# A change to a kernel

A Trainium2 kernel in Tile. Each change is traced through the code before it is run; then its result is given, and at the end why.

## The inputs

From the reference program:

~~~python
D_MODEL = 1024
BATCH = 1
SEQ = 128
DEPTH = 2
DEC_BATCH = 1
DEC_SEQ = 1024
PAST_LEN = 128
GRID_W = 64
HEAD_DIM = 64
NA_WIDTH = D_MODEL // 4
NA_HEADS = NA_WIDTH // HEAD_DIM
NA_WIN_R = 8
NA_WIN_C = 16
MLA_WIDTH = D_MODEL // 2
MLA_V = 64
MLA_HEADS = MLA_WIDTH // MLA_V
MLA_NOPE = 64
MLA_ROPE = 32
MLA_Q_RANK = 3 * D_MODEL // 8
MLA_KV_RANK = D_MODEL // 4
SGU_WIDTH = D_MODEL // 4
SGU_GROUPS = 4
SGU_CHUNK = 128
D_FF = 11 * D_MODEL // 4
CONV_W = 3
ROPE_THETA = 10000.0
EPS = 1e-6
Q_BLOCK = 128
NEG_INF = -1e30
NA_SCALE = HEAD_DIM ** -0.5
MLA_SCALE = (MLA_NOPE + MLA_ROPE) ** -0.5
PROJ_SIZES = (NA_WIDTH, NA_WIDTH, NA_WIDTH, MLA_Q_RANK, MLA_KV_RANK, MLA_ROPE, 2 * SGU_WIDTH)
IN_WIDTH = sum(PROJ_SIZES)
kernel_name = 'hybrid_na_mla_sgu_diffusion_step'
~~~

The reference program's inputs, by name, type and shape:

~~~text
x_prompt: float32 [1, 128, 1024]
x_sample: float32 [1, 1024, 1024]
cache_na_k: float32 [1, 2, 128, 4, 64]
cache_na_v: float32 [1, 2, 128, 4, 64]
cache_mla_ckv: float32 [1, 2, 128, 256]
cache_mla_krope: float32 [1, 2, 128, 32]
c: float32 [1, 1024]
c_ctx: float32 [1024]
w_mod: float32 [2, 1024, 6144]
b_mod: float32 [2, 6144]
g_mix: float32 [2, 1024]
w_in: float32 [2, 1024, 1952]
na_rpb: float32 [2, 4, 15, 31]
g_cq: float32 [2, 384]
w_uq: float32 [2, 384, 768]
g_ckv: float32 [2, 256]
w_ukv: float32 [2, 256, 1024]
g_sgu: float32 [2, 256]
w_sgu: float32 [2, 4, 128, 128]
b_sgu: float32 [2, 4, 128]
w_out: float32 [2, 1024, 1024]
g_ffn: float32 [2, 1024]
w_ffn_in: float32 [2, 1024, 5632]
ffn_conv_w: float32 [2, 3, 5632]
ffn_conv_b: float32 [2, 5632]
w_ffn_out: float32 [2, 2816, 1024]
g_final: float32 [1024]
~~~

## The kernel

This version passes the check below. Parts that the changes do not touch are left out, as marked.

~~~python
from contextlib import ExitStack
import numpy as np
import concourse.bass as bass
import concourse.tile as tile
from concourse import mybir
from concourse._compat import with_exitstack
F32 = mybir.dt.float32
F32R = mybir.dt.float32r
I32 = mybir.dt.int32
BF16 = mybir.dt.bfloat16
AF = mybir.ActivationFunctionType
ALU = mybir.AluOpType
AX = mybir.AxisListType
PSUM = bass.MemoryType.PSUM
DRAM = bass.MemoryType.DRAM
L = 2
D = 1024
T = 1152
G = 384
EPS = 1e-6
NEG = -1e30
NA_SCALE = 0.125
MLA_SCALE = float(np.float32(96.0) ** np.float32(-0.5))
FF = 22
# ... lines 25 to 33 stand in the diff
NS = 3
V_GM, V_GF, V_GCQ, V_GCKV, V_CB, V_CW, V_BM, V_GFIN = 0, 8, 16, 19, 21, 65, 197, 245
NVEC = 253
def wtiles(c):
    n = 8 * CHUNKS[c]
    per = 8 if c == LAST else {2: 8, 3: 6}[CHUNKS[c]]
# ... lines 40 to 51 left out
class WeightStream:
# ... lines 53 to 58 left out
    def _load(self, j):
        while len(self.loaded) <= j and len(self.loaded) < len(self.e):
            ap, n, kind = self.e[len(self.loaded)]
            raw = self.K.wr.tile([128, 1024], F32, tag="wraw", name="wraw")
            self.K.nc.sync.dma_start(out=raw[:, 0:n], in_=ap)
            self.loaded.append(raw)
    def _split(self, j):
        if j in self.split or j >= len(self.e) or self.e[j][2] == "raw":
            return
        self._load(j)
# ... lines 69 to 74 left out
        self.K.hilo(hl[0], hl[1], self.loaded[j][:, 0:n], pool=True)
        self.split[j] = hl
    def next(self):
        j = self.i
        self.i += 1
        self._load(j + 1)
# ... lines 81 to 83 left out
        self._load(j + 2)
        raw = self.loaded[j]
        self.loaded[j] = None
        return self.split.pop(j, None), raw
class Feat:
# ... lines 89 to 91 left out
    def _unit(self, g, k, p):
# ... lines 93 to 95 left out
        return self.s[u // 3][:, (u % 3) * G:(u % 3 + 1) * G]
    def h(self, k, g):
        return self._unit(g, k, 0)
    def l(self, k, g):
        return self._unit(g, k, 1)
class Wide:
    def __init__(self, hh, hl):
        self.hh, self.hl = hh, hl
    def h(self, k, g):
        return self.hh[k][:, g * G:(g + 1) * G]
    def l(self, k, g):
        return self.hl[k][:, g * G:(g + 1) * G]
class Kern:
    def __init__(self, ctx, tc, io):
        self.ctx, self.tc, self.nc, self.io = ctx, tc, tc.nc, io
        P = lambda name, bufs, **kw: ctx.enter_context(tc.tile_pool(name=name, bufs=bufs, **kw))
        self.cp = P("cst", 1)
# ... lines 113 to 116 left out
        self.ptp = P("pt", 2)
        self.tmp_p = P("tmp", 3)
        self.sq_p = P("sq", 2)
        self.st_p = P("st", 6)
        self.dp = P("dr", 1, space=DRAM)
# ... lines 122 to 124 left out
    def slot(self, name, dt=F32):
        return self.sp.tile([128, T], dt, tag="s", name=name)
    def tmp(self, name="tmp", dt=F32):
        return self.tmp_p.tile([128, 512], dt, tag="tmp", name=name)
    def sqt(self):
        return self.sq_p.tile([128, G], F32, tag="sq", name="sq")
    def st(self, name):
        return self.st_p.tile([128, 32], F32, tag="st", name=name)
# ... lines 133 to 139 stand in the diff
        last = len(order) - 1
        for i, k in enumerate(order):
            mm(ps, wh(k), xh(k), start=(i == 0), stop=False)
            mm(ps, wh(k), xl(k), start=False, stop=False)
# ... lines 144 to 151 stand in the diff
        self.imask = c[:, C_IM:C_IM + 10]
        self.ones = c[:, C_ON:C_ON + 3]
        self.zero = c[:, C_ON + 3:C_ON + 4]
        self.vec = [self.cp.tile([128, NVEC], F32, name=f"vec{l}") for l in range(L)]
        self.mod = [self.cp.tile([128, 48, 2], F32, name=f"mod{l}") for l in range(L)]
        self.mpart = self.cp.tile([128, 48, 2], F32, name="mpart")
        self.a1 = [self.cp.tile([128, 8, 2], F32, name=f"a1_{l}") for l in range(L)]
        self.a2 = [self.cp.tile([128, 8, 2], F32, name=f"a2_{l}") for l in range(L)]
        self.junk = self.cp.tile([128, 1024], BF16, name="junk")
# ... lines 161 to 167 stand in the diff
        for i in range(2):
            t = self.ptp.tile([128, 1024], F32, tag="pt", name="sc")
            nc.scalar.dma_start(out=t, in_=bass.AP(tensor=cc.tensor, offset=cc[i].offset, ap=[[0, 128], [1, 1024]]))
            nc.scalar.activation(out=t, in_=t, func=AF.Silu)
            self.sc.append(t)
    def mod_tile(self, l, t, conds=(0, 1), raw=None):
        nc = self.nc
        if raw is None:
            raw = self.wm.tile([128, 1024], F32, tag="wm", name="wm")
            nc.sync.dma_start(out=raw, in_=self.io["wmodT"][l, t])
        for c in conds:
            i = nc.vector.scalar_tensor_tensor(
                out=self.junk[:, 0:1024], in0=raw, scalar=1.0, in1=self.sc[c], op0=ALU.mult, op1=ALU.mult,
                accum_out=self.mpart[:, t, c:c + 1])
        return i
    def mod_finish(self, l, c0, c1, conds=(0, 1)):
        nc = self.nc
        s = slice(8 * c0, 8 * c1)
        for c in conds:
            nc.vector.tensor_tensor(out=self.mod[l][:, s, c], in0=self.mpart[:, s, c],
                                    in1=self.vec[l][:, V_BM + 8 * c0:V_BM + 8 * c1], op=ALU.add)
            for chunk, a, gcol in ((1, self.a1[l], V_GM), (4, self.a2[l], V_GF)):
                if c0 <= chunk < c1:
                    nc.vector.scalar_tensor_tensor(
                        out=a[:, :, c], in0=self.mod[l][:, 8 * chunk:8 * chunk + 8, c], scalar=1.0,
                        in1=self.vec[l][:, gcol:gcol + 8], op0=ALU.add, op1=ALU.mult)
    def m(self, l, chunk, k, cond):
        return self.mod[l][:, 8 * chunk + k, cond:cond + 1]
    @staticmethod
    def segs(g):
        return [(0, 128, 1), (128, 384, 0)] if g == 0 else [(g * G, (g + 1) * G, 0)]
    def rsqrt(self, ps, n):
        nc = self.nc
        v, y, t = self.st("rv")[:, 0:n], self.st("ry")[:, 0:n], self.st("rt")[:, 0:n]
        nc.vector.tensor_scalar(out=v, in0=ps, scalar1=EPS, scalar2=None, op0=ALU.add)
        nc.vector.tensor_scalar(out=y.bitcast(I32), in0=v.bitcast(I32), scalar1=1, scalar2=None,
                                op0=ALU.logical_shift_right)
        nc.vector.tensor_scalar(out=y.bitcast(I32), in0=y.bitcast(I32), scalar1=-1.0,
                                scalar2=float(0x5F3759DF), op0=ALU.mult, op1=ALU.add)
        for _ in range(3):
            nc.vector.tensor_tensor(out=t, in0=y, in1=y, op=ALU.mult)
# ... lines 209 to 227 stand in the diff
            t = self.sqt()
            sq(t)
            (eng or nc.gpsimd).tensor_tensor(out=self.srcs[g][0], in0=self.srcs[g][0], in1=t, op=ALU.add)
    def stats(self, srcs, onecol, ps):
        for j in range(3):
            for i, s in enumerate(srcs):
                self.nc.tensor.matmul(ps[:, j:j + 1], s[:, j * 128:(j + 1) * 128], self.ones[:, onecol:onecol + 1],
                                      start=(i == 0), stop=(i == len(srcs) - 1))
    def bcast(self, ps, y):
# ... lines 237 to 247 stand in the diff
        return self.pT.tile([128, 512], F32, tag="T", name=name)
    def obank(self, name):
        return self.pO.tile([128, 512], F32, tag="O", name=name)
    def anybank(self, name):
        self.nb += 1
        return self.sbank(name) if self.nb % 2 else self.bank(name)
    def norm_group(self, x, l, a, shc, g, f, R=None):
# ... lines 255 to 271 stand in the diff
                 lambda k: f.h(k, g), lambda k: f.l(k, g), n, order)
    def xw(self, ps, f, t, W, w, n=8):
        o = slice((t % 3) * 128, (t % 3 + 1) * 128)
        self.mm3(ps, lambda k: f.h(k, t // 3)[:, o], lambda k: f.l(k, t // 3)[:, o],
                 lambda k: W[0](k), lambda k: W[1](k), n)
    def proj(self, W, f, n=8, w=128, order=(0, 1, 2)):
        for g in order:
            ps = self.bank("pj")[:, 0:G]
            self.wx(ps, W, f, g, n, w)
            yield g, slice(g * G, (g + 1) * G), ps
    def tok_weights(self, kper, w):
        his, los = [], []
        for k0 in range(0, 8, kper):
# ... lines 285 to 291 stand in the diff
        return f(his), f(los)
    def mixer(self, l, box):
        f, norm = box.pop()
        odram = self.dp.tile([4, 128, T], F32, name=f"odram{l}")
        mix = self.sgu(l, f, odram, (1, 2, 0) if l == 0 else (0, 1, 2), norm)
        norm = None
        cq, ckv, sums = self.latents(l, f)
# ... lines 299 to 301 left out
        sums = None
# ... lines 303 to 308 left out
    def sgu(self, l, f, odram, order, norm):
        nc, io = self.nc, self.io
# ... lines 311 to 315 left out
                out=misc[64 * h:64 * h + 64, 512:768].rearrange("p (a b) -> p a b", b=128),
                in_=bass.AP(tensor=bs.tensor, offset=bs[l, h].offset, ap=[[0, 64], [256, 2], [1, 128]]))
        gs = io["gsgu"]
        nc.scalar.dma_start(out=misc[:, 768:1024],
                            in_=bass.AP(tensor=gs.tensor, offset=gs[l].offset, ap=[[0, 128], [1, 256]]))
# ... lines 321 to 342 stand in the diff
            va = vg[t // 3][:, (t % 3) * 256:(t % 3) * 256 + 256]
            nc.scalar.activation(out=va, in_=ps[:, 0:256], func=AF.Gelu_apprx_tanh)
            sq = self.tmp("vsq")
            nc.scalar.activation(out=sq[:, 0:256], in_=va, func=AF.Square, accum_out=ss[:, t:t + 1])
            if t == 0:
                nc.vector.tensor_copy(self.krtok[:, 0, :], ps[:, 256:288])
                nc.gpsimd.dma_start(out=io["nkr"][l], in_=self.krtok[:, 0, :])
            else:
                r = self.tmp("kr")
                nc.vector.tensor_tensor(out=r[:, 0:64], in0=ps[:, 256:320], in1=tabk[:, (t - 1) * 64:t * 64],
# ... lines 353 to 359 stand in the diff
        def mix():
            oc = [self.slot("oc") for _ in range(2)]
            vt = lambda t: vg[t // 3][:, (t % 3) * 256:(t % 3) * 256 + 256]
            for t in range(9):
                nc.vector.scalar_tensor_tensor(out=vt(t), in0=vt(t), scalar=y[:, t:t + 1], in1=misc[:, 768:1024],
                                               op0=ALU.mult, op1=ALU.mult)
            for t0 in range(0, 9, 3):
                for gp in range(2):
                    ps = self.bank("mx")
# ... lines 369 to 373 left out
                    mt = self.tmp("mt")
                    b = misc[:, 512 + gp * 128:512 + gp * 128 + 128].unsqueeze(1).to_broadcast([128, 3, 128])
                    r3 = lambda a: a[:, 0:G].rearrange("p (t x) -> p t x", x=128)
                    nc.vector.tensor_tensor(out=r3(mt), in0=r3(ps), in1=b, op=ALU.add)
                    cs = slice(t0 * 128, (t0 + 3) * 128)
                    nc.gpsimd.tensor_tensor(out=oc[gp][:, cs], in0=mt[:, 0:G], in1=u[gp][:, cs], op=ALU.mult)
# ... lines 380 to 382 left out
    def latents(self, l, f):
        nc = self.nc
        raws, sums = [], []
        for n in (3, 2):
            s = self.slot("ssum")
            for i in range(n):
                W, _ = self.W.next()
                r = self.slot("lat")
                for g, cs, ps in self.proj(W, f):
                    nc.vector.tensor_copy(r[:, cs], ps)
                    if i == 0:
                        nc.scalar.activation(out=s[:, cs], in_=r[:, cs], func=AF.Square)
                    else:
                        t = self.tmp("lsq")
                        nc.scalar.activation(out=t[:, 0:G], in_=r[:, cs], func=AF.Square)
                        nc.gpsimd.tensor_tensor(out=s[:, cs], in0=s[:, cs], in1=t[:, 0:G], op=ALU.add)
                raws.append(r)
                if l == 0:
                    self.mod_some(0, KN["ml"])
            sums.append(s)
        return raws[:3], raws[3:], sums
    def lat_norm(self, l, cq, ckv, sums):
        nc, vec = self.nc, self.vec[l]
        for g in range(3):
            cs = slice(g * G, (g + 1) * G)
            for raws, onecol, gcol, bank in ((ckv, 2, V_GCKV, self.obank), (cq, 1, V_GCQ, self.sbank)):
                R = self.rstd([sums[onecol - 1][:, cs]], onecol, bank("R"))
                for k, r in enumerate(raws):
                    nc.vector.scalar_tensor_tensor(out=r[:, cs], in0=r[:, cs], scalar=vec[:, gcol + k:gcol + k + 1],
                                                   in1=R, op0=ALU.mult, op1=ALU.mult)
        for k in range(2):
            nc.sync.dma_start(out=self.io["nckv"][l, k], in_=ckv[k][:, 0:128])
    def emit_T(self, u, i):
# ... lines 416 to 418 left out
        Tt = self.bank("T")
        for b, (s, pc) in enumerate(blocks):
            nc.tensor.transpose(Tt[:, b * 128:(b + 1) * 128], u["P"][s][:, pc:pc + 128], self.I)
        if i % 2 == 0:
            u["pt"] = self.ptp.tile([128, 1024], F32, tag="pt", name="PT")
        PT = u["pt"][:, (i % 2) * 512:(i % 2) * 512 + n]
        (nc.scalar.copy if u["cp"][i] == "A" else nc.vector.tensor_copy)(PT, Tt[:, 0:n])
        u["PT"][i] = PT
    def emit_PV(self, u, i):
# ... lines 428 to 431 left out
        PT = u["PT"].pop(i)
        for w, c0, n, o0, grp in u["pv"][i]:
            u["nop"][grp] += 1
            nc.tensor.matmul(u["O"][64 * grp:64 * grp + 64, o0:o0 + n], w, PT[:, c0:c0 + n],
                             start=(u["nop"][grp] == 1), stop=(u["nop"][grp] == u["tot"][grp]))
    def emit_fin(self, u):
        nc = self.nc
        O = u["O"]
        r = self.st("rr")
        nc.vector.reciprocal(r[:, 0:2], u["sm"][:, 0:2])
        for s in range(2):
            nc.tensor.matmul(O[64 * s:64 * s + 64, 256:384], r[:, s:s + 1].to_broadcast([128, 64]), self.I,
                             start=True, stop=True)
        c = self.tmp("cb")
        nc.scalar.copy(c[0:64, 0:256], O[64:128, 0:256])
        nc.vector.tensor_tensor(out=c[0:64, 0:256], in0=O[0:64, 0:256], in1=c[0:64, 0:256], op=ALU.add)
        d = u.get("dst")
        d = c[0:64, 256:512] if d is None else d
        for s in range(2):
            cs = slice(s * 128, s * 128 + 128)
            nc.vector.tensor_tensor(out=d[:, cs], in0=c[0:64, cs], in1=O[64 * s:64 * s + 64, 256:384], op=ALU.mult)
        if "dma" in u:
            nc.sync.dma_start(out=u["dma"], in_=d)
    def run_units(self, units):
        prev = None
        for u in units + [None]:
            nb = len(prev["tb"]) if prev else 0
            done_t = done_pv = 0
            def step(upto):
                nonlocal done_t, done_pv
                while done_pv < upto:
                    while done_t < min(done_pv + 4, nb):
# ... lines 464 to 467 left out
            if u:
                u["tot"] = [0, 0]
                for b in u["pv"]:
                    for *_, grp in b:
# ... lines 472 to 477 left out
            if prev:
                self.emit_fin(prev)
                for fn in prev.get("after", ()):
                    fn()
            prev = u
    def na(self, l, f, odram, mla):
        nc, io = self.nc, self.io
        units = []
        raw = {}
        for nm in ("q", "k"):
            for i in range(2):
                W, _ = self.W.next()
                r = raw[nm, i] = self.slot(nm + "raw")
                for g, cs, ps in self.proj(W, f):
                    if nm == "k":
                        nc.vector.tensor_copy(r[:, cs], ps)
                    else:
                        nc.scalar.mul(r[:, cs], ps, -NA_SCALE)
                if l == 0:
                    self.mod_some(0, KN["mq"])
                if (nm, i) in KN["early"]:
                    for z in KN["early"][nm, i]:
                        mla[z]()
                if nm == "k":
                    nc.sync.dma_start(out=io["nk"][l, i], in_=r[:, 0:128])
        r = None
        kso = self.slot("kso", F32R)
        ksv = kso[:, 0:512].rearrange("p (h x) -> p h x", x=128)
        st = {}
        def head(h):
            i, hh = h // 2, h % 2
            ck = self.tmp("ck")
            nc.scalar.dma_start(out=ck[:, 0:128], in_=io["cak"][l, i])
            rows = slice(64 * hh, 64 * hh + 64)
            QH, QL, KS = self.slot("QH", F32R), self.slot("QL", F32R), self.slot("KS", F32R)
            q, k = raw["q", i][rows, :], raw["k", i][rows, :]
            if hh:
                raw["q", i] = raw["k", i] = None
            for o in (0, 64):
                nc.scalar.copy(QH[o:o + 64, :], q)
            for o in (0, 64):
                e = nc.gpsimd if o else nc.vector
                e.tensor_tensor(out=QL[o:o + 64, :], in0=q, in1=QH[64 * hh:64 * hh + 64, :].bitcast(F32),
                                op=ALU.subtract)
            other = slice(64 - 64 * hh, 128 - 64 * hh)
            for dst_h, dst_l, src in ((KS[rows, 128:T], KS[other, 128:T], k[:, 128:T]),
                                      (KS[rows, 0:128], KS[other, 0:128], ck[rows, 0:128]),
                                      (ksv[rows, h, :], ksv[other, h, :], k[:, 0:128])):
                nc.scalar.copy(dst_h, src)
                nc.gpsimd.tensor_tensor(out=dst_l, in0=src, in1=dst_h.bitcast(F32), op=ALU.subtract)
            st[h] = (QH, QL, KS)
# ... lines 529 to 536 stand in the diff
            for j in range(2):
                ps = self.pT.tile([128, 512], F32, tag="T", name="bp")
                nc.tensor.matmul(ps[:, 0:448], self.Perm, Tr[:, j * 448:(j + 1) * 448], start=True, stop=True)
                nc.vector.tensor_tensor(out=BE[:, j * 448:(j + 1) * 448].rearrange("p (r c) -> p r c", c=64),
                                        in0=ps[:, 0:448].rearrange("p (r c) -> p r c", c=64),
                                        in1=self.cmask.unsqueeze(1).to_broadcast([128, 7, 64]), op=ALU.add)
            nc.gpsimd.memset(BI[:, 0:128], 0.0)
            nc.gpsimd.tensor_tensor(out=BI[:, 128:768].rearrange("p (r c) -> p r c", c=64),
                                    in0=BE[:, 128:768].rearrange("p (r c) -> p r c", c=64),
                                    in1=self.imask.unsqueeze(2).to_broadcast([128, 10, 64]), op=ALU.add)
            st["b", h] = (BE, BI)
        def S(h, j, u, s):
            QH, QL, KS = st[h]
            BE, BI = st["b", h]
            a = min(max(2 * j - 4, 0), 8) if j in (0, 1, 6, 7) else 2 * j - 4
            inner = 2 <= j <= 5
            nk = 5 if inner else 4
            p0, p1 = self.sbank("S"), self.sbank("S")
            base = KS[:, 0:1]
            c0 = 128 + a * 64
            kseg = bass.AP(tensor=KS.tensor, offset=base.offset, ap=[list(KS.ap[0]), [c0, 2], [1, 128]])
            qs = slice(128 + 128 * j, 256 + 128 * j)
            n1 = (nk - 1) * 128
            o = p0[:, 0:256].rearrange("p (a b) -> p a b", b=128)
            for i, Q in enumerate((QH, QL)):
                nc.tensor.matmul(o, Q[:, qs], kseg, start=(i == 0), stop=(i == 1))
            for i, Q in enumerate((QH, QL)):
                nc.tensor.matmul(p1[:, 0:n1], Q[:, qs], KS[:, c0 + 128:c0 + nk * 128], start=(i == 0), stop=(i == 1))
            P = self.slot("P")
            mx = self.st("mx")
# ... lines 567 to 572 left out
            for i, (src, b, o, n) in enumerate(parts):
                nc.vector.tensor_tensor_reduce(out=P[:, o:o + n], in0=src, in1=b, op0=ALU.add, op1=ALU.min, scale=1.0,
                                               scalar=(mx[:, i - 1:i] if i else 3e38), accum_out=mx[:, i:i + 1])
            if s == 0:
                u["sm"] = self.st("sm")
            n = 128 + nk * 128
            nc.scalar.activation(out=P[:, 0:n], in_=P[:, 0:n], func=AF.Exp, bias=mx[:, i:i + 1], scale=-1.0,
# ... lines 580 to 582 left out
        bias(0)
        Wv = [self.W.next()[0] for _ in range(2)]
        Wv = [lambda k, p=p, Wv=Wv: Wv[k // 4][p][:, k % 4 * 256:k % 4 * 256 + 256] for p in range(2)]
        V = [self.slot("V") for _ in range(3)]
        vt = lambda kt: V[kt // 4][:, (kt % 4) * 256:(kt % 4) * 256 + 256]
        nc.scalar.dma_start(out=vt(0), in_=io["cav"][l])
        for t in range(9):
            ps = self.bank("pva")[:, 0:256]
            self.xw(ps, f, t, Wv, 256)
            nc.scalar.copy(vt(t or 9), ps)
            if l == 0:
                self.mod_some(0, KN["mva"])
            if t == 0:
                nc.sync.dma_start(out=io["nv"][l], in_=vt(9))
# ... lines 597 to 621 left out
        def ctx_half(i):
            ps = self.pT.tile([128, 512], F32, tag="T", name="cS")
            for hh in range(2):
                QH, QL, _ = st[2 * i + hh]
# ... lines 626 to 654 left out
    def ctx_pv(self, n, V):
# ... lines 656 to 661 left out
        PT = self.tmp("cPT")
        nc.scalar.copy(PT[:, 0:w], Tt[:, 0:w])
        O = self.obank("cO")
        at = lambda j, o: O[64 * (j % 2):64 * (j % 2) + 64, o + (j // 2) * 128:o + (j // 2) * 128 + 128]
# ... lines 666 to 672 left out
    def mla(self, l, cq, ckv):
        nc, io = self.nc, self.io
        lo, hi = slice(0, 64), slice(64, 128)
# ... lines 676 to 724 left out
        def vprep():
            C1 = m["C1"]
            W, raw = self.W.next()
# ... lines 728 to 742 left out
    def mla_run(self, l, m):
        nc, io = self.nc, self.io
        lo, hi = slice(0, 64), slice(64, 128)
# ... lines 746 to 758 left out
        def kprep(pr):
            W, raw = self.W.next()
            ps = self.pT.tile([128, 512], F32, tag="T", name="ko")
# ... lines 762 to 775 left out
        def qprep(h):
            W, _ = self.W.next()
            QH, QL = self.slot("mqh", F32R), self.slot("mql", F32R)
# ... lines 779 to 787 left out
        def S(h, j, u, s):
            if s == 0 and u.get("pre"):
                u["pre"]()
            QH, QL = qs[h]
# ... lines 792 to 795 left out
            for b in range(3):
                o = self.sbank("S")[:, 0:G]
                cs = slice(b * G, (b + 1) * G)
# ... lines 799 to 808 left out
        def ctx_att(half):
            ps = self.pT.tile([128, 512], F32, tag="T", name="cS")
# ... lines 811 to 813 left out
            self.ctx_pv(4, lambda j: vown[:, (half * 4 + j) * 64:(half * 4 + j + 1) * 64])
            for j in range(2):
                nc.scalar.copy(ob[half * 2 + j][:, 0:128], self.ctx_o[:, j * 128:(j + 1) * 128])
        units = []
        for h in range(8):
            for p in range(4):
# ... lines 820 to 825 left out
                u = {"S": lambda u, s, h=h, p=p: S(h, 2 * p + s, u, s), "tb": tb, "pv": pv, "P": {}, "PT": {},
                     "cp": CP_MLA, "h": h, "p": p}
# ... lines 828 to 850 left out
    def out_proj(self, l, ob, odram):
        nc, io = self.nc, self.io
# ... lines 853 to 861 left out
        order = [0, 1, 6, 7, 2, 3, 4, 5]
        for k in order:
            oh[k], ol[k] = self.slot("oh", F32R), self.slot("ol", F32R)
            self.hilo(oh[k], ol[k], o[k])
            o[k] = None
        for i in range(4):
            ob[i] = None
        x = []
        for k in range(8):
# ... lines 871 to 877 stand in the diff
            self.wx(p, W, of, g, order=order)
            self.resid(x[m], p, l, 2, m, g)
            self.sq_add(m, x[m], g)
            while todo and todo[0][0] <= m and todo[0][1] <= g:
                todo.pop(0)[2]()
        todo = []
        for m in range(6):
            W, _ = self.W.next()
            for g in range(3):
                blk(m, W, g)
        W6, W7 = self.W.next()[0], self.W.next()[0]
        f = Feat(self)
        for g in range(3):
            blk(6, W6, g)
            blk(7, W7, g)
            todo.append((6, g + 1, lambda g=g: self.norm_group(x, l, self.a2[l], 3, g, f)))
        todo.pop(0)[2]()
        return x, [f]
    def resid(self, x, ps, l, chunk, m, g):
        for c0, c1, cond in self.segs(g):
            self.nc.vector.scalar_tensor_tensor(out=x[:, c0:c1], in0=ps[:, c0 - g * G:c1 - g * G],
                                                scalar=self.m(l, chunk, m, cond), in1=x[:, c0:c1],
                                                op0=ALU.mult, op1=ALU.add)
    def conv(self, l, ps, prev, ft, acc, g):
        nc, vec = self.nc, self.vec[l]
        w = lambda i: vec[:, V_CW + 44 * i + ft:V_CW + 44 * i + ft + 1]
        c = g * G
        nc.scalar.activation(out=acc[:, c:c + G], in_=ps[:, 0:G], func=AF.Identity, scale=w(1),
                             bias=vec[:, V_CB + ft:V_CB + ft + 1])
        def tap(i, p, s, d, n):
            nc.vector.scalar_tensor_tensor(out=acc[:, d:d + n], in0=p[:, s:s + n], scalar=w(i), in1=acc[:, d:d + n],
                                           op0=ALU.mult, op1=ALU.add)
        for a, b in ((0, 128), (128, G)) if g == 0 else ((0, G),):
            tap(0, ps, a, c + a + 1, b - a - 1)
            tap(2, ps, a + 1, c + a, b - a - 1)
        if g:
            tap(0, prev, G - 1, c, 1)
            tap(2, ps, 0, c - 1, 1)
    def ffn(self, l, x, box):
        nc = self.nc
        f = box.pop()
# ... lines 919 to 922 left out
        for op in SCHED:
            if op[0] == "in":
                i = op[1]
                Ws, accs, last = [None] * 2, [None] * 2, [None] * 2
                todo = [(j, g) for g in range(3) for j in range(2)] if i == 0 else \
                    [(j, g) for j in range(2) for g in range(3)]
                for j, g in todo:
                    ft = i + FF * j
                    if g == 0:
                        Ws[j], _ = self.W.next()
                        accs[j] = self.slot("acc")
                    ps = self.bank("f") if j else self.sbank("f")
                    self.wx(ps[:, 0:G], Ws[j], f, g)
                    self.conv(l, ps, last[j], ft, accs[j], g)
                    last[j] = ps
                ga, va = accs
                nc.scalar.activation(out=ga, in_=ga, func=AF.Silu)
                nc.gpsimd.tensor_tensor(out=ga, in0=ga, in1=va, op=ALU.mult)
                ah, al = self.slot("ah", F32R), self.slot("al", F32R)
                self.hilo(ah, al, ga, pool=True)
                acts[i] = (ah, al)
                if l + 1 < L:
                  with self.tc.issue_after(self.last_norm.ins):
                    while mt < 48 and mt * 22 < 48 * (i + 1):
                        self.mod_tile(l + 1, mt)
# ... lines 948 to 953 left out
            per, _ = wtiles(ci)
            af = Wide(*zip(*[acts.pop(f0 + k) for k in range(n)]))
            def blk(m, g, Ws):
                ps = self.anybank("o")
                un = lambda p: lambda k: Ws[(m * n + k) // per][p][:, (m * n + k) % per * 128:((m * n + k) % per + 1) * 128]
                self.mm3(ps[:, 0:G], un(0), un(1), lambda k: af.h(k, g), lambda k: af.l(k, g), n)
                self.resid(x[m], ps, l, 5, m, g)
            Ws = []
            if ci < LAST:
                for m in range(8):
                    if (m + 1) * n > len(Ws) * per:
                        Ws.append(self.W.next()[0])
                    for g in range(3):
                        blk(m, g, Ws)
            else:
# ... lines 969 to 975 stand in the diff
                    else:
                        self.final_group(x, g)
                for g in range(3):
                    for m in range(8):
                        blk(m, g, Ws)
                        self.sq_add(m, x[m], g)
# ... lines 982 to 989 left out
    def final_group(self, x, g):
        nc = self.nc
        R = self.rstd(self.srcs.pop(g), 0, self.obank("R"))
        cs = slice(g * G, (g + 1) * G)
        for k in range(8):
            if k % 3 == 0:
                y = self.slot("yt")
            t = y[:, k % 3 * G:(k % 3 + 1) * G]
            nc.vector.scalar_tensor_tensor(out=t, in0=x[k][:, cs], scalar=self.vec[0][:, V_GFIN + k:V_GFIN + k + 1],
                                           in1=R, op0=ALU.mult, op1=ALU.mult)
            nc.sync.dma_start(out=self.io["yT"][k, :, cs], in_=t)
    def weights(self):
        io = self.io
# ... lines 1003 to 1005 left out
        for l in range(L):
            f = io["win_f"][l]
            e += [(f[0], 1024, "hl"), (f[1], 1024, "hl")]
            for k0 in range(0, 8, 3):
                n = (min(8, k0 + 3) - k0) * 320
                e.append((io["win_v"][l, :, k0 * 320:k0 * 320 + n], n, "raw"))
# ... lines 1012 to 1014 left out
            for h in range(8):
                if h == 0:
                    e.append((io["wv"][l], 1024, "hl"))
                if h % 2 == 0:
                    e.append((io["wk"][l, h // 2], 256, "hl"))
# ... lines 1020 to 1022 left out
            for op in SCHED:
# ... lines 1024 to 1026 left out
                per, nt = wtiles(op[1])
                w = per * 128
                for _ in range(nt):
# ... lines 1030 to 1033 left out
    def mod_some(self, l, n):
        for _ in range(n):
            if self.mt < 48:
                r = self.slot("wmraw")[:, 0:1024]
                self.nc.sync.dma_start(out=r, in_=self.io["wmodT"][l, self.mt])
                self.mod_tile(l, self.mt, raw=r)
                self.mt += 1
                if self.mt == 48:
                    self.mod_finish(l, 2, 6)
    def run(self):
        nc, io = self.nc, self.io
        self.nb = 0
        self.constants()
        self.W = WeightStream(self, self.weights())
# ... lines 1048 to 1056 stand in the diff
                ps = self.sbank("ccb")
                cs = slice(j * 512, (j + 1) * 512)
                nc.tensor.matmul(ps, self.I[0:1, 0:1].to_broadcast([1, 128]), row[c][0:1, cs], start=True, stop=True)
                nc.scalar.activation(out=self.sc[c][:, cs], in_=ps, func=AF.Silu)
        row = None
        x = [self.slot("x") for _ in range(8)]
        def load_x(g):
# ... lines 1064 to 1117 stand in the diff
            x, f = self.mixer(l, f)
            f = self.ffn(l, x, f)
@with_exitstack
def hybrid_step(ctx, tc, io):
    k = Kern(ctx, tc, io)
    k.run()
# ... lines 1124 to 1130 left out
    S = np.concatenate([-sr, sr, -sc, sc], 1).astype(np.float32)
    return C, S
_SWAP = np.array(list(range(8, 16)) + list(range(0, 8)) + list(range(24, 32)) + list(range(16, 24)))
def _ktiles(w):
    K, N = w.shape
    return np.ascontiguousarray(w.reshape(K // 128, 128, N).transpose(1, 0, 2))
def _cols(v):
    return np.ascontiguousarray(v.reshape(-1, 128).T)
def _layout(a):
    d = {}
    xcat = np.concatenate([a["x_prompt"][0], a["x_sample"][0]], 0)
    d["xT"] = xcat.T.reshape(8, 128, T)
    d["wmodT"] = a["w_mod"].transpose(0, 2, 1).reshape(L, 48, 128, 1024)
    d["cc"] = np.stack([a["c"][0], a["c_ctx"]])
    d["ccT"] = d["cc"].reshape(2, 8, 128).transpose(2, 1, 0).reshape(128, 16)
    d["wsc"] = a["w_mod"][0][:, 1024:2048].reshape(8, 128, 1024)
    d["vecs"] = np.stack([np.concatenate(
# ... lines 1148 to 1160 left out
    wuq, wk, wvv, wo, wfi, wfo = [], [], [], [], [], []
    for l in range(L):
# ... lines 1163 to 1168 left out
        wk.append(np.stack([_ktiles(kv[:, 2 * p:2 * p + 2, 0:64].reshape(256, 128)).reshape(128, 256)
# ... lines 1170 to 1176 left out
        for ci, n in enumerate(CHUNKS):
            per, nt = wtiles(ci)
# ... lines 1179 to 1193 left out
    cst = np.zeros((128, NCST), np.float32)
# ... lines 1195 to 1202 left out
    ri = np.arange(10)
# ... lines 1204 to 1207 left out
    C, S = _rope_tables()
# ... lines 1209 to 1217 left out
def kernel(**inputs):
# ... lines 1219 to 1222 left out
    io = {k: nc.dram_tensor(k, v.shape, F32, kind="ExternalInput").ap() for k, v in arrays.items()}
    for k, s in _OUTS.items():
        io[k] = nc.dram_tensor(k, s, F32, kind="ExternalOutput").ap()
# ... lines 1226 to 1229 left out
    nk = r["nk"].reshape(L, 4, 64, 128).transpose(0, 3, 1, 2)
# ... lines 1231 to 1238 left out
~~~

## The check

Each version is built for the chip and then run in the instruction-level simulator with its race detector on. The run must end, and the outputs must be finite and agree with the reference within bounds. A version can fail by a data race, a semaphore race, a deadlock, NaN or inf, wrong values, a read of memory that it has not written, or a refusal by the build. The simulator fills memory that was never written with NaN and refuses most reads of bytes that still belong to an earlier tile. Tile gives a tile its slot at its first write; tiles of one tag take their slots in the order in which the code first writes them, while other ready work may be reordered; a deadlock over slots is found when the kernel is built. The race detector takes semaphore waits and drains, with what follows from them, as order. Queue order serves between TensorE's matmuls and transposes, except in the row-tile case below; on another engine it does not order a compute instruction's write after an earlier compute instruction's read, whatever the distance. It also counts as data races, when nothing orders them, two engines on one PSUM bank and 32-partition quadrant, reads included; two matmuls from different row tiles of one tiling mode into one bank and quadrant; and two Pool instructions in which different Q7 cores both read or both write the same 16 partitions, the cores being counted from each operand's start partition. A wait on an engine's compute instruction covers its earlier compute instructions. Most reads of SBUF or PSUM bytes last written under another tensor's name are refused, padding included.

## Change 1, to the kernel above

~~~diff
--- before.py
+++ after.py
@@ -25,9 +25,9 @@
 CHUNKS = [2, 2, 3, 3, 3, 3, 3, 3]
 LAST = len(CHUNKS) - 1
 AHEAD = 1
-KN = dict(mv=[2] * 9, ml=3, mq=0, mva=0, early={}, kvp=(1, 1), qp=(1, 1, 1),
+KN = dict(twp=False, wj=2, vj=(0, 0, 9), rk=1, sd={}, wk=4, ri=0, se=lambda nc, k, n: nc.gpsimd if k == 4 else nc.vector, xat=3, mv=[1] * 9, ml=2, mq=2, mva=1, early={}, kvp=(1, 1), qp=(1, 1, 1),
           after={0: "h1 b1", 1: "kv", 2: "q", 4: "h2 b2", 7: "c0 d0 d1", 8: "h3 b3 kk", 9: "kr", 12: "v", 14: "begin", 15: "c1"})
-SH_ACT, LO_DVE = (0, 2, 4, 6), (3,)
+LO_DVE = (0, 2, 4, 6)
 CP_NA, CP_MLA = "AVA", "AAAAA"
 C_I, C_P, C_CM, C_IM, C_ON = 0, 128, 256, 320, 330
 NCST = 334
@@ -133,7 +133,9 @@
     def hilo(self, hi, lo, src, pool=False):
         self.nc.scalar.copy(hi, src)
         e = self.nc.gpsimd if pool else self.nc.vector
-        e.tensor_tensor(out=lo, in0=src, in1=hi.bitcast(F32), op=ALU.subtract)
+        i = e.tensor_tensor(out=lo, in0=src, in1=hi.bitcast(F32), op=ALU.subtract)
+        if pool:
+            self.last_pool = i
     def mm3(self, ps, wh, wl, xh, xl, n, order=None):
         order = order or list(range(n))
         mm = self.nc.tensor.matmul
@@ -144,8 +146,7 @@
             mm(ps, wl(k), xh(k), start=False, stop=(i == last))
     def constants(self):
         nc, io = self.nc, self.io
-        c = self.cp.tile([128, NCST], F32, name="cst")
-        nc.sync.dma_start(out=c, in_=io["cst"])
+        c = self.cst = self.cp.tile([128, NCST], F32, name="cst")
         self.I = c[:, C_I:C_I + 128]
         self.Perm = c[:, C_P:C_P + 128]
         self.cmask = c[:, C_CM:C_CM + 64]
@@ -161,7 +162,7 @@
         self.krtok = self.cp.tile([128, 9, 32], F32, name="krtok")
     def constants2(self):
         for l in range(L):
-            self.nc.scalar.dma_start(out=self.vec[l], in_=self.io["vecs"][l])
+            self.nc.sync.dma_start(out=self.vec[l], in_=self.io["vecs"][l])
     def load_cond(self):
         nc, cc = self.nc, self.io["cc"]
         self.sc = []
@@ -209,19 +210,21 @@
             nc.vector.scalar_tensor_tensor(out=t, in0=t, scalar=-0.5, in1=v, op0=ALU.mult, op1=ALU.mult)
             self.last_rs = nc.vector.scalar_tensor_tensor(out=y, in0=t, scalar=1.5, in1=y, op0=ALU.add, op1=ALU.mult)
         return y
-    def sq_begin(self, late=None):
-        self.sumsq, self.late, self.srcs = self.slot("sumsq"), late, {}
-        self.sqx = self.slot("sqx") if late is not None else None
+    def sq_begin(self, direct):
+        self.sumsq, self.direct, self.srcs = self.slot("sumsq"), direct, {}
+        self.sqn, self.sqx = 0, None
     def sq_add(self, k, x, g, eng=None):
         nc = self.nc
         cs = slice(g * G, (g + 1) * G)
         sq = lambda o: nc.scalar.activation(out=o, in_=x[:, cs], func=AF.Square)
-        direct = (5, 6, 7) if g == self.late else ()
         if k == 0:
             self.srcs[g] = [self.sumsq[:, cs]]
             sq(self.srcs[g][0])
-        elif k in direct:
-            o = self.sqx[:, (k - 5) * G:(k - 4) * G]
+        elif k in self.direct.get(g, ()):
+            if self.sqn % 3 == 0:
+                self.sqx = self.slot("sqx")
+            o = self.sqx[:, self.sqn % 3 * G:self.sqn % 3 * G + G]
+            self.sqn += 1
             sq(o)
             self.srcs[g].append(o)
         else:
@@ -237,11 +240,12 @@
         for i in range(3):
             self.nc.tensor.matmul(ps[:, i * 128:(i + 1) * 128], y[:, i:i + 1].to_broadcast([128, 128]),
                                   self.I, start=True, stop=True)
-    def rstd(self, srcs, onecol, bank):
+    def rstd(self, srcs, onecol, bank, bcast=True):
         self.stats(srcs, onecol, bank[:, 384:387])
         y = self.rsqrt(bank[:, 384:387], 3)
-        self.bcast(bank, y)
-        return bank[:, 0:G]
+        if bcast:
+            self.bcast(bank, y)
+        return bank[:, 0:G] if bcast else (bank, y)
     def sbank(self, name):
         return self.pS.tile([128, 512], F32, tag="S", name=name)
     def bank(self, name):
@@ -255,17 +259,24 @@
         nc = self.nc
         R = self.rstd(self.srcs.pop(g), 0, self.obank("R")) if R is None else R
         for k in range(8):
-            t = self.tmp("nt")
+            t = self.tmp("nt")[:, 0:G]
+            hi, lo = f.h(k, g), f.l(k, g)
+            fused = k in LO_DVE
+            if not fused:
+                i = nc.vector.tensor_tensor(out=t, in0=x[k][:, g * G:(g + 1) * G], in1=R, op=ALU.mult)
             for c0, c1, cond in self.segs(g):
                 o = slice(c0 - g * G, c1 - g * G)
-                i = nc.vector.scalar_tensor_tensor(out=t[:, o], in0=x[k][:, c0:c1], scalar=a[:, k, cond:cond + 1],
-                                                   in1=R[:, o], op0=ALU.mult, op1=ALU.mult)
-                sh = self.m(l, shc, k, cond)
-                if k in SH_ACT:
-                    nc.scalar.activation(out=t[:, o], in_=t[:, o], func=AF.Identity, bias=sh)
+                al, sh = a[:, k, cond:cond + 1], self.m(l, shc, k, cond)
+                if fused:
+                    nc.vector.scalar_tensor_tensor(out=t[:, o], in0=x[k][:, c0:c1], scalar=al, in1=R[:, o],
+                                                   op0=ALU.mult, op1=ALU.mult)
+                    nc.scalar.activation(out=hi[:, o], in_=t[:, o], func=AF.Identity, bias=sh)
+                    i = nc.vector.scalar_tensor_tensor(out=lo[:, o], in0=t[:, o], scalar=sh, in1=hi[:, o].bitcast(F32),
+                                                       op0=ALU.add, op1=ALU.subtract)
                 else:
-                    i = nc.vector.tensor_scalar(out=t[:, o], in0=t[:, o], scalar1=sh, scalar2=None, op0=ALU.add)
-            self.hilo(f.h(k, g), f.l(k, g), t[:, 0:G], pool=k not in LO_DVE)
+                    nc.scalar.activation(out=t[:, o], in_=t[:, o], func=AF.Identity, bias=sh, scale=al)
+            if not fused:
+                self.hilo(hi, lo, t, pool=True)
         self.last_norm = i
     def wx(self, ps, W, f, g, n=8, w=128, w0=0, order=None):
         self.mm3(ps, lambda k: W[0][:, w0 + k * w:w0 + (k + 1) * w], lambda k: W[1][:, w0 + k * w:w0 + (k + 1) * w],
@@ -285,7 +296,7 @@
             n = (min(8, k0 + kper) - k0) * w
             _, raw = self.W.next()
             hi, lo = self.slot("twh", F32R), self.slot("twl", F32R)
-            self.hilo(hi[:, 0:n], lo[:, 0:n], raw[:, 0:n], pool=True)
+            self.hilo(hi[:, 0:n], lo[:, 0:n], raw[:, 0:n], pool=KN["twp"])
             his.append(hi)
             los.append(lo)
         f = lambda a: lambda k: a[k // kper][:, (k % kper) * w:(k % kper + 1) * w]
@@ -321,22 +332,9 @@
         nc.scalar.dma_start(out=tabk[:, 0:512], in_=io["tabk"])
         u = [self.slot("u") for _ in range(2)]
         Ws = [self.W.next()[0] for _ in range(2)]
-        for j, g in enumerate(order):
-            if norm:
-                norm(g)
-            if j == 2:
-                W = self.tok_weights(3, 320)
-            for i in range(2):
-                ps = self.anybank("pj")[:, 0:G]
-                self.wx(ps, Ws[i], f, g)
-                nc.scalar.activation(out=u[i][:, g * G:(g + 1) * G], in_=ps, func=AF.Gelu_apprx_tanh)
-        norm = None
-        if l == 0:
-            with self.tc.issue_after(self.last_norm.ins):
-                self.mod_some(0, 2)
         vg = [self.slot("vg") for _ in range(3)]
         ss = self.st("ss")
-        for i in range(9):
+        def vtile(i):
             t = order[i // 3] * 3 + i % 3
             ps = self.bank("pv")
             self.xw(ps[:, 0:320], f, t, W, 320)
@@ -353,7 +351,23 @@
                                         op=ALU.mult)
                 nc.gpsimd.tensor_tensor(out=self.krtok[:, t, :], in0=r[:, 0:32], in1=r[:, 32:64], op=ALU.add)
             if l == 0:
-                self.mod_some(0, KN["mv"][i])
+                if i >= 0:
+                  with self.tc.issue_after(self.last_norm.ins):
+                    self.mod_some(0, KN["mv"][i])
+        nv = 0
+        for j, g in enumerate(order):
+            if j == KN["wj"]:
+                W = self.tok_weights(3, 320)
+            for i in range(2):
+                if norm:
+                    norm(g, i)
+                ps = self.anybank("pj")[:, 0:G]
+                self.wx(ps, Ws[i], f, g)
+                nc.scalar.activation(out=u[i][:, g * G:(g + 1) * G], in_=ps, func=AF.Gelu_apprx_tanh)
+            while nv < KN["vj"][j]:
+                vtile(nv)
+                nv += 1
+        norm = None
         sm = self.st("sm")
         nc.vector.tensor_scalar(out=sm[:, 0:9], in0=ss[:, 0:9], scalar1=1.0 / 256, scalar2=None, op0=ALU.mult)
         y = self.rsqrt(sm[:, 0:9], 9)
@@ -529,8 +543,9 @@
         def bias(h):
             Tr = self.wm.tile([128, 1024], F32, tag="wm", name="Tr")
             rp = io["rpbp"]
-            for half in range(2):
-                nc.gpsimd.dma_start(
+            with self.tc.issue_after(self.last_pool.ins):
+              for half in range(2):
+                  nc.gpsimd.dma_start(
                     out=Tr[64 * half:64 * half + 64, 0:896].rearrange("p (r c) -> p r c", c=64),
                     in_=bass.AP(tensor=rp.tensor, offset=rp[l, h, 1 - half].offset, ap=[[1, 64], [127, 14], [1, 64]]))
             BE, BI = self.slot("BE"), self.slot("BI")
@@ -871,7 +886,7 @@
             t = self.slot("x")
             nc.scalar.dma_start(out=t, in_=(io["xT"][k] if l == 0 else self.xdram[k]))
             x.append(t)
-        self.sq_begin(2)
+        self.sq_begin({2: (5, 6, 7)})
         of = Wide(oh, ol)
         def blk(m, W, g):
             p = self.anybank("wo")[:, 0:G]
@@ -969,7 +984,7 @@
                 f = None
                 Ws = [self.W.next()[0] for _ in range(wtiles(ci)[1])]
                 out = Feat(self)
-                self.sq_begin(2)
+                self.sq_begin({2: (5, 6, 7)})
                 def fin(g):
                     if l + 1 < L:
                         self.norm_group(x, l + 1, self.a1[l + 1], 0, g, out)
@@ -1048,9 +1063,7 @@
         row = self.slot("ccrow"), self.slot("ccrow")
         for c in range(2):
             nc.sync.dma_start(out=row[c][0:1, 0:1024], in_=io["cc"][c:c + 1, :])
-        ct = self.st("ct")
-        nc.sync.dma_start(out=ct[:, 0:16], in_=io["ccT"])
-        nc.scalar.activation(out=ct[:, 16:32], in_=ct[:, 0:16], func=AF.Silu)
+        nc.sync.dma_start(out=self.cst, in_=io["cst"])
         self.sc = [self.ptp.tile([128, 1024], F32, tag="pt", name="sc") for _ in range(2)]
         for c in range(2):
             for j in range(2):
@@ -1064,54 +1077,65 @@
             for k in range(8):
                 cs = slice(g * G, (g + 1) * G)
                 nc.sync.dma_start(out=x[k][:, cs], in_=io["xT"][k, :, cs])
-        load_x(1)
-        self.constants2()
-        self.sq_begin()
-        for k in range(8):
-            self.sq_add(k, x[k], 1, nc.vector)
         raws = []
         for t in range(8):
             r = self.slot("wmraw")[:, 0:1024]
             nc.sync.dma_start(out=r, in_=io["wmodT"][0, t])
             raws.append(r)
-        R = {1: self.rstd(self.srcs.pop(1), 0, self.bank("R"))}
-        pm = [self.sbank("pm") for _ in range(2)]
+            if t == KN["xat"]:
+                load_x(1)
+        ct = self.st("ct")
+        nc.sync.dma_start(out=ct[:, 0:16], in_=io["ccT"])
+        nc.scalar.activation(out=ct[:, 16:32], in_=ct[:, 0:16], func=AF.Silu)
+        self.sq_begin(KN["sd"])
+        for c in range(2):
+            for t in range(8):
+                last = self.mod_tile(0, t, (c,), raw=raws[t])
+        raws = None
         for k in range(8):
-            if k == 4:
-                self.W._load(1)
+            self.sq_add(k, x[k], 1)
+        pm = self.sbank("pm")
+        q4 = [slice(32 * j, 32 * j + 2) for j in range(4)]
+        for k in range(8):
             r = self.slot("wmraw")[:, 0:1024]
             nc.sync.dma_start(out=r, in_=io["wsc"][k])
-            for j in range(2):
-                nc.tensor.matmul(pm[j][0:2, :], ct[:, 16 + 2 * k:18 + 2 * k], r[:, j * 512:(j + 1) * 512],
+            for j in range(4):
+                nc.tensor.matmul(pm[q4[j], 0:256], ct[:, 16 + 2 * k:18 + 2 * k], r[:, j * 256:(j + 1) * 256],
                                  start=(k == 0), stop=(k == 7))
-        with self.tc.issue_after(self.last_rs.ins):
-            for t in range(8):
-                last = self.mod_tile(0, t, raw=raws[t])
-        raws = None
+            if k == KN["rk"]:
+                R1, y = self.rstd(self.srcs.pop(1), 0, self.bank("R"), False)
+            if k == KN["wk"]:
+                self.W._load(1)
+        self.constants2()
+        self.bcast(R1, y)
+        R = {1: R1[:, 0:G]}
+        load_x(2)
+        load_x(0)
         pt = self.obank("pmT")
-        for j in range(2):
-            row = self.tmp("mrow")
-            nc.scalar.copy(row[0:2, :], pm[j][0:2, :])
-            for i in range(4):
-                nc.tensor.transpose(pt[:, 8 * j + 2 * i:8 * j + 2 * i + 2], row[0:2, i * 128:(i + 1) * 128],
-                                    self.I[0:2, 0:2])
+        row = self.tmp("mrow")
+        for j in range(4):
+            nc.scalar.copy(row[q4[j], 0:256], pm[q4[j], 0:256])
+            for i in range(2):
+                nc.tensor.transpose(pt[:, 4 * j + 2 * i:4 * j + 2 * i + 2], row[q4[j], i * 128:(i + 1) * 128],
+                                    self.I[q4[j], q4[j]])
         with self.tc.issue_after(last.ins):
             nc.vector.tensor_copy(self.mpart[:, 8:16, :].rearrange("p a b -> p (a b)"), pt[:, 0:16])
         self.mod_finish(0, 0, 2)
-        load_x(2)
-        load_x(0)
         self.mt = 16
         self.xdram = self.dp.tile([8, 128, T], F32, name="xdram")
         f = Feat(self)
         xs = {g: x for g in range(3)}
         x = None
-        def norm0(g, f=f):
-            x = xs.pop(g)
-            self.norm_group(x, 0, self.a1[0], 0, g, f, R.pop(g))
-            if g:
+        def norm0(g, i, f=f):
+            if i == 0:
+                x = xs.pop(g)
+                self.norm_group(x, 0, self.a1[0], 0, g, f, R.pop(g))
+                if g:
+                    n = {1: 2, 2: 0}[g]
+                    for k in range(8):
+                        self.sq_add(k, x[k], n, KN["se"](nc, k, n))
+            if i == KN["ri"] and g:
                 n = {1: 2, 2: 0}[g]
-                for k in range(8):
-                    self.sq_add(k, x[k], n, nc.vector)
                 R[n] = self.rstd(self.srcs.pop(n), 0, self.bank("R"))
         f = [(f, norm0)]
         for l in range(L):
~~~

### Trace

1. The hunks in order.
- `KN`: new keys; `SH_ACT` removed; `LO_DVE = (0, 2, 4, 6)`.
- `hilo`: records `self.last_pool`.
- `constants`: `cst` allocated, its load moved to `run`.
- `constants2`: `vec` loads move to the sync queue.
- `sq_begin`/`sq_add`: `direct` dict, `sqx` slot (tag "s") allocated on demand.
- `rstd`: optional `bcast`.
- `norm_group`: fused and unfused paths, tag "tmp", `hi`/`lo` F32R.
- `tok_weights`: lo half on VectorE.
- `sgu`: `vtile`, `norm(g, i)`, `mod_some` counts.
- `bias`: `issue_after` on the Pool DMAs.
- Two `sq_begin({2: (5, 6, 7)})` calls.
- `run`: load order, `pm` one bank of tag "S" with four partition slices, `row[q4[j]]`, transposes into `pt` (tag "O"), `norm0(g, i)`.

2. Constants. `nc.sync.dma_start(out=self.cst, ...)` stands before the `ccb` matmuls that read `self.I`, so `I` and `ones` are written first. Does anything read `vec` before the moved `self.constants2()`? `mod_tile` reads only `raw` and `self.sc`; `mod_finish(0, 0, 2)` is the first reader and comes after the load in code order. Closed.

3. `mod_some` count. Before: 2 + 9×2 + 5×3 = 35, against 48 − 16 = 32 needed. After: nine `vtile` calls ×1, five latent tiles ×2, four q/k tiles ×2, nine V tiles ×1: 9 + 10 + 8 + 9 = 36. `self.mt` is 25 after `sgu`, 35 after `latents`, 43 after q/k, and 48 at V tile t = 4. `mod_finish(0, 2, 6)` then runs inside `na`, ahead of `out_proj`, the first printed reader of chunks 2 to 5. The `if self.mt < 48` guard absorbs the surplus.

4. `sq_add`. With `{2: (5, 6, 7)}`, k = 5, 6, 7 of g = 2 give `sqn` 0, 1, 2, columns 0, 384, 768 up to 1152 = T, as before. With `sd={}` no `sqx` is taken. In `run`, `eng` is now None, so the adds for g = 1 go to Pool on all 128 partitions from partition 0; each core keeps its own 16 partitions, and the tracked read-after-write on `sumsq` orders the chain.

5. `norm_group`. Fused, k = 0: `t = x*al*R`, `hi = t + sh` rounded to F32R, `lo = (t + sh) - hi`. Unfused, k = 1: `t = x*R`, then `t = al*t + sh` per segment, then `hilo`. Both equal the old formula up to rounding. For g = 0 the segments cover columns 0:128 and 128:384, so `hi` and `lo` are fully written. Each VectorE op has at most one PSUM tensor input, `R`. `self.last_norm` ends on k = 7's VectorE multiply. No fault here.

6. `sgu` order for l = 0, `order = (1, 2, 0)`. j = 0: `norm0(1, 0)` pops `xs[1]` and `R[1]`, squares group 2, and with `ri=0` sets `R[2]`. `norm0(1, 1)` does nothing. j = 1 pops `R[2]` and sets `R[0]`. j = 2 builds `W` first, then pops `R[0]`; `g` is 0 so nothing follows. `vj[2] = 9` runs all `vtile` calls after `W` is bound. The weight stream order, two "hl" entries then three "raw", is unchanged. `load_x(2)` and `load_x(0)` precede these reads. `ss` of tag "st" (6 slots) is now allocated earlier, but its slot comes at its first write in `vtile(0)`, after the last `rsqrt`. What `norm` is for l = 1 is in lines left out.

7. `bias(0)` needs `self.last_pool`; `norm_group` sets it at k = 1 through `hilo(..., pool=True)`, well before `na`. The edge points from a later Pool DMA to an earlier Pool op, so by itself, slots apart, it forms no cycle.

8. The `pm` matmuls. Output partitions are 0:2, 32:34, 64:66, 96:98, columns 0:256 of one bank; `lhsT` is [128, 2] from partition 0. These are four column tiles of one row tile. Does `start=(k == 0)` for j = 1 clear the bits of j = 0? The Trainium skill, "PSUM — Partial Sum Buffer", states that the cleared region is the bank on the quadrants written, and that groups in different quadrants are independent. k = 1..7 therefore accumulate. `stats` at k = 1 writes the bank of tag "T". The sums are sound: `pm[32j + c, n]` is condition c of feature 256j + n.

9. The copies. `nc.scalar.copy(row[q4[j], 0:256], pm[q4[j], 0:256])` reads after k = 7 and writes only the rows the transposes read. Target column 4j + 2i holds feature block 2j + i: j = 0 gives 0 and 2, j = 3, i = 1 gives 14:16. That matches `mpart[:, 8:16, :]` flattened. `self.I[q4[j], q4[j]]` is a 2×2 identity on the same partitions as the data. Layout is right.

10. The transposes. Before, all eight read `row[0:2, ...]` and `self.I[0:2, 0:2]`, a single row tile at partition 0. Now the operands start at partitions 0, 0, 32, 32, 64, 64, 96, 96. The Trainium skill, "TensorE: Matmul & The Clock Gate", states that the row of the tile position follows the start partition of the operands, with 0/32/64/96 allowed, and that different row groups run concurrently. So these are four row tiles, each with K = 2 and 128 output partitions, one tiling mode. All write `pt`, one `obank` tile, across all four quadrants, columns 0:4, 4:8, 8:12, 12:16.

11. What orders the transposes of j = 0 before those of j = 1? The j = 1 transpose waits on ScalarE's copy j = 1. That copy reads `pm[32:34]` and writes `row[32:34]`; the j = 0 transposes read `row[0:2]` and write `pt`. There is no shared byte and no shared bank, so the copy waits only on the `pm` matmuls, which come before every transpose. No wait chain leads from a j = 0 transpose to a j = 1 transpose. Queue order remains, and the check says it does not serve across row tiles. The Trainium skill, "PSUM — Partial Sum Buffer", says different row tiles cannot use one bank at once, that software must synchronize them, and that such writes raise the collision error. Tile gives two TensorE instructions queue order only. The second transpose of j = 0 and the first of j = 1 are an unordered pair on one bank and quadrant; j = 1/2 and 2/3 repeat it.

12. Slots. The prologue holds two `ccrow`, eight `x`, eight `raws`, `sumsq` and `wsc` tiles of tag "s"; the `raws` are released by VectorE ops that need only `self.sc`. The pool size is in lines left out. `R1` holds one "T" bank until `norm_group`, as before.

13. Weighing. Steps 2 to 9 close on printed lines, and step 12 shows no cycle. The fault of step 11 is structural, holds on every schedule, and lies in the prologue, before any output is written. A build refusal of the partition-96 operands is the only earlier candidate, and step 10 finds those positions legal. The forecast is a PSUM bank conflict between row tiles on `pt`, reported as a data race.

Verdict before the run: it fails with a data race (chance of passing: 15 in 100).

### Result

The version failed with a data race.

~~~text
PsumBankConflict: PSUM bank conflict (core 0): PE WRITE(pmT_291) and the earlier PE WRITE(pmT_291) both use PSUM bank 7, partitions 0-31, and nothing orders them: the earlier instruction is PE instruction #44 and engine PE is only synchronized with PE instructions through #42. PSUM collision: two Tensor Engine matmuls from different row tiles (stationary operands at SBUF partitions 0 and 32, tiling mode 32x128) write the same PSUM bank quadrant (partitions 0-127 and 0-127) without ordering. The PE array runs different row tiles of one tiling mode concurrently; on trn2 this is NRT error 1004 (PSUM_COLLISION) at 4 or more fp32 columns per matmul and silently wrong sums at 1-2 columns.
Prior Instruction I-295 :  PE Matmult out=[dt.float32@pmT_291_set+2:[[512, 128], [1, 2]]] in=[dt.float32@cst_93_set:[[334, 2], [1, 2]], dt.float32@mrow_292_set+128:[[512, 2], [1, 128]]] start_tensor_calc=True stop_tensor_calc=True is_transpose=True tile_size=(32, 128) tile_position=(0, 0) 
Current Instruction I-297 :  PE Matmult wait:S[Activation_49]>=17 out=[dt.float32@pmT_291_set+4:[[512, 128], [1, 2]]] in=[dt.float32@cst_93_set+10720:[[334, 2], [1, 2]], dt.float32@mrow_292_set+16384:[[512, 2], [1, 128]]] start_tensor_calc=True stop_tensor_calc=True is_transpose=True tile_size=(32, 128) tile_position=(32, 0) 
~~~

## Trying a fix

Step 11 found this fault. PE #44 (I-295) is the second transpose of j = 0 at tile position (0, 0); I-297 is the first of j = 1 at (32, 0). Both write `pmT_291` in bank 7, and PE is synchronized only through #42. All four row slices need one row tile.

~~~diff
--- before.py
+++ after.py
@@ -1113,10 +1113,12 @@
         load_x(0)
         pt = self.obank("pmT")
-        row = self.tmp("mrow")
         for j in range(4):
-            nc.scalar.copy(row[q4[j], 0:256], pm[q4[j], 0:256])
+            if j % 2 == 0:
+                row = self.tmp("mrow")
+            c0 = j % 2 * 256
+            nc.scalar.copy(row[0:2, c0:c0 + 256], pm[q4[j], 0:256])
             for i in range(2):
-                nc.tensor.transpose(pt[:, 4 * j + 2 * i:4 * j + 2 * i + 2], row[q4[j], i * 128:(i + 1) * 128],
-                                    self.I[q4[j], q4[j]])
+                nc.tensor.transpose(pt[:, 4 * j + 2 * i:4 * j + 2 * i + 2],
+                                    row[0:2, c0 + i * 128:c0 + (i + 1) * 128], self.I[0:2, 0:2])
         with self.tc.issue_after(last.ins):
             nc.vector.tensor_copy(self.mpart[:, 8:16, :].rearrange("p a b -> p (a b)"), pt[:, 0:16])
~~~

Every transpose now reads partitions 0:2 of `row` and `self.I`, so all eight share one row tile and queue order serves on `pt`. `pm` keeps its one bank and four column tiles. ScalarE moves partitions 32, 64 and 96 down to 0, as `emit_fin` already does from 64. Two `mrow` tiles of 512 columns fit the three "tmp" slots, as before the change. The remaining risk is a later race or wrong value that the early stop hid. Chance of passing: 85 in 100.

The patched version passed the check.

The run confirms that the patch passes the check; the patched version was not run on a chip. It cures the fault: all eight transposes now sit in one row tile, where queue order serves. It gives up running the transposes in four row tiles and takes a second `mrow` tile. The cause's "need one row tile" is false: a separate PSUM tile for each row tile, or a wait chain, would also serve.

## Why change 1 failed

The deciding rule is the one that step 11 cites: different row tiles of one tiling mode may not write one bank and quadrant unsynchronized. Before the change every transpose read `row[0:2, ...]`, one row tile, where queue order serves.

A chip is exposed too: the PSUM page that step 11 cites gives silently wrong sums at 1-2 fp32 columns per matmul, and each transpose writes 2. These transposes were not run on a chip.

The trace in hindsight. Steps 10 and 11 decided it and named the reported pair.

Step 11's "such writes raise the collision error" is false for this width: the page gives the error at 4 or more fp32 columns and silently wrong sums at 1-2. Step 6's "after the last `rsqrt`" is false: `self.rsqrt(sm[:, 0:9], 9)` follows the `vtile` calls.

The first result settles step 13's doubt: the build accepted the partition-96 operands and found no slot deadlock. Step 12 rested on a left-out pool size, and step 6 left `norm` for l = 1 open, so step 13's "Steps 2 to 9 close on printed lines" is false for step 6. Step 13's "the only earlier candidate" is false too: with the pool size left out, a slot deadlock found at the build was also open. The trace named no second fault, and the patched version, which mends only the transposes, showed none in the check.

To carry over. When a change makes the SBUF operands of small matmuls or transposes start at different partitions among 0, 32, 64 and 96, list the PSUM bank and quadrants each one writes. Two row tiles of one tiling mode that write one bank and quadrant need a wait chain or an explicit drain between them, since TensorE queue order does not cover them; otherwise put them in one row tile or give each its own PSUM tile.
